# A change to a kernel

A Trainium2 kernel in raw Bass. Each change is traced through the code before it is run; then its result is given, and at the end why.

## The inputs

From the reference program:

~~~python
D_MODEL = 1024
BATCH = 1
SEQ = 1024
DEPTH = 1
DEC_BATCH = 1
DEC_SEQ = 256
PAST_LEN = 128
GRID_W = 64
N_HEADS_NA = 8
HEAD_DIM = 64
NA_WIDTH = N_HEADS_NA * HEAD_DIM
NA_KH = 8
NA_KW = 16
N_FOURIER_GROUPS = 4
FOURIER_GROUP_DIM = 128
FOURIER_WIDTH = N_FOURIER_GROUPS * FOURIER_GROUP_DIM
IN_WIDTH = 3 * NA_WIDTH + FOURIER_WIDTH + 2 * D_MODEL
SPLITS = (NA_WIDTH, 2 * NA_WIDTH, 3 * NA_WIDTH, 3 * NA_WIDTH + FOURIER_WIDTH,
          3 * NA_WIDTH + FOURIER_WIDTH + D_MODEL)
N_EXPERTS = 16
EXPERT_FF = 2048
EC_CAPACITY_FACTOR = 2
RMS_EPS = 1e-6
kernel_name = "hybrid_na_fnet_ec_encoder"
_drawn_inputs = setup_inputs
def setup_inputs(seed: int = 0) -> dict:
    key = jax.random.key(seed)
    ks = jax.random.split(key, 16)
    f32 = jnp.float32
    nrm = lambda k, shape, s: jax.random.normal(k, shape, f32) * s
    return {
        "x_prompt": nrm(ks[0], (BATCH, SEQ, D_MODEL), 1.0),
        "x_sample": nrm(ks[1], (DEC_BATCH, DEC_SEQ, D_MODEL), 1.0),
        "norm1_g": 1.0 + nrm(ks[2], (DEPTH, D_MODEL), 0.02),
        "w_in": nrm(ks[3], (DEPTH, D_MODEL, IN_WIDTH), D_MODEL ** -0.5),
        "q_norm_g": 1.0 + nrm(ks[4], (DEPTH, HEAD_DIM), 0.02),
        "k_norm_g": 1.0 + nrm(ks[5], (DEPTH, HEAD_DIM), 0.02),
        "rpb": nrm(ks[6], (DEPTH, N_HEADS_NA, 2 * NA_KH - 1, 2 * NA_KW - 1), 0.5),
        "w_na_out": nrm(ks[7], (DEPTH, NA_WIDTH, D_MODEL), NA_WIDTH ** -0.5),
        "w_fourier": nrm(ks[8], (DEPTH, FOURIER_WIDTH, D_MODEL), FOURIER_WIDTH ** -0.5),
        "w_out": nrm(ks[9], (DEPTH, D_MODEL, D_MODEL), D_MODEL ** -0.5),
        "norm2_g": 1.0 + nrm(ks[10], (DEPTH, D_MODEL), 0.02),
        "w_router": nrm(ks[11], (DEPTH, D_MODEL, N_EXPERTS), D_MODEL ** -0.5),
        "w_gate_e": nrm(ks[12], (DEPTH, N_EXPERTS, D_MODEL, EXPERT_FF), D_MODEL ** -0.5),
        "w_up_e": nrm(ks[13], (DEPTH, N_EXPERTS, D_MODEL, EXPERT_FF), D_MODEL ** -0.5),
        "w_down_e": nrm(ks[14], (DEPTH, N_EXPERTS, EXPERT_FF, D_MODEL), EXPERT_FF ** -0.5),
    }
def setup_inputs(seed=0):
    import zlib
    import numpy as np
    out = dict(_drawn_inputs(seed))
    spreads = {}
    factors = {'norm1_g': 4.265, 'q_norm_g': 7.334, 'k_norm_g': 8.0, 'norm2_g': 3.862}
    for name, (base, spread) in spreads.items():
        noise = np.random.default_rng([zlib.crc32(name.encode()), seed]).standard_normal(out[name].shape)
        drawn = base * np.exp(spread * noise) if base else spread * noise
        out[name] = __import__('jax').numpy.asarray(drawn.astype(out[name].dtype))
    for name, factor in factors.items():
        out[name] = (out[name] * factor).astype(out[name].dtype)
    return out
~~~

## The kernel

This version passes the check below. Parts that the changes do not touch are left out, as marked.

~~~python
from contextlib import ExitStack
import concourse.bass as bass
import concourse.mybir as mybir
import numpy as np
F32 = mybir.dt.float32
F32R = mybir.dt.float32r
BF16 = mybir.dt.bfloat16
U32 = mybir.dt.uint32
ALU = mybir.AluOpType
ACT = mybir.ActivationFunctionType
AX = mybir.AxisListType
P = 128
D = 1024
KT = D // P
S_PROMPT, S_SAMPLE = 1024, 256
TOK = S_PROMPT + S_SAMPLE
NT = TOK // P
PT_TILES = S_PROMPT // P
CHUNKS = [(0, 512), (512, 512), (1024, 256)]
BANK = 512
GRID = 64
HEADS, DH = 8, 64
NA = HEADS * DH
KH, KW = 8, 16
# ... lines 25 to 29 left out
EXPERTS, FF = 16, 2048
FT = FF // P
CAP_P = 2 * S_PROMPT // EXPERTS
CAP_S = 2 * S_SAMPLE // EXPERTS
CAP = CAP_P + CAP_S
EPS = 1e-6
MASKED = -1e30
S_ROWS = S_SAMPLE // GRID
S_BIAS = 2 * S_ROWS - 2
RPB_H, RPB_W = 2 * KH - 1, 2 * KW - 1
ROWS = S_PROMPT // GRID
# ... lines 41 to 63 left out
def attention_tiles():
    tiles = []
    last = S_PROMPT // P - 1
    for i in range(S_PROMPT // P):
        lo, hi = max(i - 1, 0), min(i + 1, last)
        tiles.append((lo, hi - lo + 1, "all" if i == 0 else "edge" if i == last else "inner"))
    for r in range(0, S_SAMPLE // GRID, 2):
# ... lines 71 to 84 stand in the diff
    with ctx:
        def sem(name):
            return ctx.enter_context(nc.semaphore(name))
        skew = nc.dram_tensor("skew_dram", (HEADS * RPB_H, GRID, SKEW), F32, kind="Internal").ap()
        shifted = nc.dram_tensor("shifted_dram", (HEADS, ROWS, PAD), F32, kind="Internal").ap()
        xn_dram = nc.dram_tensor("xn_dram", (TOK, D), F32, kind="Internal").ap()
        base = -(-nc.sbuf_base // 32) * 32
        cursor = [base]
        def region(nbytes):
            at = cursor[0]
            cursor[0] += -(-nbytes // 32) * 32
            return at
        def at(name, shape, offset, dt=F32):
            return nc.alloc_sbuf_tensor_at(name, shape, dt, offset=offset)
# ... lines 99 to 111 stand in the diff
        eps = put("eps", [P, 1])
        wr_sb = put("wr_sb", [P, KT, EXPERTS])
        ss = put("ss", [P, A_TILES])
        lnv = put("lnv", [P, A_TILES])
        rstd = put("rstd", [P, A_TILES])
        neg_max = put("neg_max", [P, P_SLOTS])
# ... lines 118 to 127 stand in the diff
        ofT_s = put("ofT_s", [P, FG, S_SAMPLE])
        onaT_s_at = region(0)
        onaT_s = put("onaT_s", [P, NA // P, S_SAMPLE])
        lo_at = [region(0)]
        hx_lo[0] = put("hx_lo0", [P, KT, BANK], F32R)
        lo_at.append(region(0))
        hx_lo[1] = put("hx_lo1", [P, KT, BANK], F32R)
        ofT_at = region(0)
        ofT_p = put("ofT_p", [P, FG, S_PROMPT])
        onaT_at = region(0)
        onaT_p = put("onaT_p", [P, NA // P, S_PROMPT])
        Z0 = cursor[0]
        Z = [Z0]
        def z(name, shape, dt=F32):
            t = at(name, shape, Z[0], dt)
            Z[0] += -(-(2 if dt == BF16 else 4) * int(np.prod(shape[1:])) // 32) * 32
            return t
# ... lines 145 to 148 left out
        Z[0] = Z0
# ... lines 150 to 165 left out
        Z[0] = onaT_at
# ... lines 167 to 176 left out
        Z[0] = clear_at + 7 * 1024
# ... lines 178 to 181 left out
        Z[0] = Z0
# ... lines 183 to 195 left out
        Z[0] = parts_at
# ... lines 197 to 203 left out
        Z[0] = clear_at
# ... lines 205 to 209 left out
        Z[0] = Z0
# ... lines 211 to 227 left out
        w_out_sb = [at(f"w_out_sb{h}", [P, 4, D], a) for h, a in enumerate((lo_at[1], ofT_at))]
        w_out_lo = [at(f"w_out_lo{h}", [P, 4, D], a, F32R) for h, a in enumerate((lo_at[1], ofT_at))]
        w_out_hi = [at(f"w_out_hi{h}", [P, 4, D], a, F32R) for h, a in enumerate((hi1_at, onaT_at))]
        m_tok_hi = [at(f"m_tok_hi{u}", [P, KT, P], free_at + 8 * KT * P * u, F32R) for u in range(2)]
        m_tok_lo = [at(f"m_tok_lo{u}", [P, KT, P], free_at + 8 * KT * P * u + 4 * KT * P, F32R) for u in range(2)]
        x_res = [at(f"x_res{u}", [P, D], lo_at[0] + 4 * D * u) for u in range(2)]
        xn = [at(f"xn{u}", [P, D], lo_at[0] + 4 * D * u) for u in range(2)]
        x1 = [at(f"x1_{u}", [P, D], lo_at[0] + 4 * D * (2 + u)) for u in range(2)]
        h2T = [at(f"h2T{u}", [P, KT, P], lo_at[0] + 4 * D * (2 + u)) for u in range(2)]
        log_tok = at("log_tok", [P, NT, EXPERTS], tail_at)
        Z[0] = route_at
        exp_tok = z("exp_tok", [P, NT, EXPERTS])
        aff_tok = z("aff_tok", [P, PT_TILES, EXPERTS])
# ... lines 241 to 265 stand in the diff
        assert Z[0] <= Z0 + 4 * (KT * TOK + KT * D)
        xg_first = at("xg_first", [P, D], Z0 + 4 * (KT * TOK + KT * D) - 4 * 1024 * 3)
        h2T_last = at("h2T_last", [P, KT, P], Z0 + 4 * (KT * TOK + KT * D) - 4 * 1024 * 5)
        act_hl = z("act_hl", [P, FT, 2, CAP], F32R)
        act_b = z("act_b", [P, FT, CAP], BF16)
        x_hl = z("x_hl", [P, KT, 2, CAP], F32R)
        x_b = z("x_b", [P, KT, CAP], BF16)
        x_f = z("x_f", [P, KT, CAP])
        act_f = [z(f"act_f{u}", [P, 2, CAP]) for u in range(2)]
        gu = [z(f"gu{u}", [P, 2, CAP]) for u in range(2)]
        lows = [z("lows0", [P, 2, CAP])]
# ... lines 277 to 283 stand in the diff
        def bank(b, n=BANK, parts=slice(0, P), first=0):
            return ps[parts, b * BANK + first:b * BANK + first + n]
# ... lines 286 to 288 left out
        def hx_hi_tile(t):
            c = t // 4
            first = P * t - CHUNKS[c][0]
            return hx_hi[c][:, :, first:first + P]
        def hx_lo_tile(t):
            c = t // 4
            first = P * t - CHUNKS[c][0]
# ... lines 296 to 300 left out
        def m_tile(t, k0, kn):
            c = t // 4
            first = P * t - CHUNKS[c][0]
# ... lines 304 to 306 left out
        def by_columns(n, c):
            if c == 2:
                return qkvT[:, n, S_PROMPT:TOK]
            half = ROWS // 2
# ... lines 311 to 404 left out
        r_tr = sem("r_tr")
# ... lines 406 to 409 left out
        r_top = sem("r_top")
        raw_loaded = [sem(f"raw_loaded{s}") for s in range(RAW_SLOTS)]
        hi_ready = sem("hi_ready")
# ... lines 413 to 418 left out
        first_idx = sem("first_idx")
        first_x = sem("first_x")
        cols_ready = sem("cols_ready")
# ... lines 422 to 428 stand in the diff
        x_hi_ready = sem("x_hi_ready")
        x_b_ready = sem("x_b_ready")
# ... lines 431 to 437 left out
        act_ready = sem("act_ready")
        down_ready = sem("down_ready")
# ... lines 440 to 445 stand in the diff
            engine.sem_inc(passed, 1)
        def wait_consumed(engine, e, v):
# ... lines 448 to 455 left out
        def raw_half(v):
            c, half = place_of(v)
# ... lines 458 to 468 left out
        def _(sp):
# ... lines 470 to 488 left out
            sp.dma_start(g2_sb[:, :], g2).then_inc(small_loaded, 16)
# ... lines 490 to 500 left out
            def bias_loads(hp):
# ... lines 502 to 507 left out
                for hh in range(2):
                    for ri in range(2):
                        rows = skew[bass.ds((hp * 2 + hh) * RPB_H + (KH - S_ROWS + 1 - ri), S_BIAS), :, :]
                        src = bass.AP(rows.tensor, rows.offset + (GRID - 1),
                                      [[SKEW - 1, GRID], [GRID * SKEW, S_BIAS], [1, GRID]])
                        sp.dma_start(raw_sample[GRID * ri:GRID * ri + GRID, hh, :, :], src).then_inc(b_loaded, 16)
# ... lines 514 to 549 left out
            def expert_load(e, c):
                s = c % RAW_SLOTS
                n = 512 if c < 8 else 256
                w, col = ((w_g, w_u)[c % 2], c // 2 * n) if c < 8 else (w_d, (c - 8) * n)
# ... lines 554 to 571 left out
            def store_xn(t):
                sp.wait_ge(o_xn, t + 1)
                sp.dma_start(xn_dram[ts(t, P), :], xn[t % 2][:, :]).then_inc(xn_stored[t % 2], 16)
# ... lines 575 to 597 left out
            for u in range(2):
                sp.wait_ge(x1_stored[u], 16 * (NT // 2))
# ... lines 600 to 606 stand in the diff
                    if place_of(v)[0] == c:
                        wait_split(sp, e, v)
# ... lines 609 to 617 left out
                wait_chunk_split(EXPERTS - 1, c)
                expert_load(EXPERTS - 1, c + RAW_SLOTS)
# ... lines 620 to 627 stand in the diff
            pool.memset(eps[:, :], EPS).then_inc(eps_ready, 1)
            pool.wait_ge(ident_ready, 1)
            pool.affine_select(out=ident[:, :], in_=ident[:, :], compare_op=ALU.not_equal, fill=1.0,
# ... lines 631 to 636 stand in the diff
            pool.wait_ge(pad_ready, 3)
            pool.dma_start(rpb_pad[:, GRID - KW:GRID - KW + RPB_W], rpb.rearrange("h j x -> (h j) x"))\
# ... lines 639 to 652 left out
            pool.dma_start(shifted, rpb_wide[:, :].rearrange("q (o x) -> q o x", o=1)
                           .broadcast_to([HEADS, ROWS, PAD])).then_inc(skew_stored, 16)
            pool.dma_start(skew, rpb_pad[:, :].rearrange("q (o x) -> q o x", o=1)
                           .broadcast_to([HEADS * RPB_H, GRID, SKEW])).then_inc(skew_stored, 16)
# ... lines 657 to 669 left out
            def mask_bias(hp):
                pool.wait_ge(b_loaded, hp * 16 * BIAS_LOADS + 16 * BIAS_LOADS)
                pool.wait_ge(o_out, hp * NT + 1)
                for hh in range(2):
                    pool.tensor_tensor(bias_near[:, hh, :, :], raw_near[:, hh, :, :].rearrange("p r y -> p y r"),
                                       rows_b, ALU.add).then_inc(b_step, 1)
                    pool.tensor_tensor(bias_sample[:, hh, :, :], raw_sample[:, hh, :, :],
                                       mask_b.broadcast_to([P, S_BIAS, GRID]), ALU.add).then_inc(b_step, 1)
# ... lines 678 to 735 left out
            pool.wait_ge(first_idx, 1)
            pool.tensor_copy(idx_gather[:, 0:1], idx_t[:, 0, 0:1]).then_inc(xg_count, 1)
            pool.wait_ge(m_gate, 6 * KT)
            for u in range(2):
                pool.wait_ge(xn_stored[u], 16 * (PT_TILES // 2))
# ... lines 741 to 755 stand in the diff
                    .then_inc(xg_count, 1)
                pool.wait_ge(xg_count, n + 1)
# ... lines 758 to 771 stand in the diff
                    .then_inc(sc_count, 1)
                pool.wait_ge(sc_count, e * 2 + 2)
                pool.sem_inc(cols_ready, 1)
                if e + 2 < EXPERTS:
                    pool.wait_ge(x_tr, 3 * (e + 2))
                    gather(e + 2)
                pool.wait_ge(y_ready, e * 4 + 5)
# ... lines 779 to 787 stand in the diff
            act.wait_ge(eps_ready, 1)
            def inv_rms(step, n, src, u, length):
                act.wait_ge(step, n + 1)
                act.activation(lnv[:, u:u + 1], src, ACT.Ln, bias=eps[:, 0:1], scale=1.0 / length)\
# ... lines 792 to 794 left out
            def statistics(t):
# ... lines 796 to 798 left out
                inv_rms(a_stat, t * 3, ss[:, u:u + 1], u, D)
# ... lines 800 to 963 left out
            act.wait_ge(x_out, 2)
            act.activation(x_hl[:, :, 0, first_p], x_f[:, :, first_p], ACT.Copy).then_inc(first_x, 1)
            high_part(0, 1, first=True)
            act.activation(x_b[:, :, first_p], x_f[:, :, first_p], ACT.Copy).then_inc(first_x, 1)
            high_part(0, 3, first=True)
            def token_high(n):
                act.wait_ge(x_out, 3 * n + 3)
                act.activation(x_hl[:, :, 0, :], x_f[:, :, :], ACT.Copy).then_inc(x_hi_ready, 1)
                act.activation(x_b[:, :, :], x_f[:, :, :], ACT.Copy).then_inc(x_b_ready, 1)
            act.wait_ge(x_out, 3)
            act.activation(x_hl[:, :, 0, first_s], x_f[:, :, first_s], ACT.Copy).then_inc(x_hi_ready, 1)
            act.wait_ge(first_x, 2)
            act.activation(x_b[:, :, first_s], x_f[:, :, first_s], ACT.Copy).then_inc(x_b_ready, 1)
# ... lines 977 to 1024 left out
        def _(dve):
            dve.sem_inc(o_out, 1)
            dve.sem_inc(lo_dve, LEAD)
            dve.sem_inc(y_ready, 1)
            def times_gain(out, src, gain, inner):
                return dve.tensor_tensor(out, src, gain.rearrange("p (k o) -> p k o", o=1)
                                         .broadcast_to([P, gain.shape[1], inner]), ALU.mult)
# ... lines 1032 to 1039 left out
            dve.tensor_copy(g_row[:, :], ps[:, 6 * BANK:6 * BANK + D]).then_inc(g_ready, 1)
            dve.wait_ge(g_ready, 1)
            def norm(t):
                u = t % A_TILES
                dve.wait_ge(a_stat, t * 3 + 3)
                dve.scalar_tensor_tensor(xn_a[t % A_SLOTS][:, :], x_in[u][:, :], rstd[:, u:u + 1], g_row[:, :],
                                         ALU.mult, ALU.mult).then_inc(a_norm, 1)
# ... lines 1047 to 1065 left out
            for n in range(2):
                sign = 1.0 - 2.0 * n
                dve.tensor_scalar(dft_i[:, n, 0:FD], s_part, sign, None, ALU.mult).then_inc(f_signed, 1)
                dve.tensor_scalar(dft_i[:, n, FD:2 * FD], c_part, -sign, None, ALU.mult).then_inc(f_signed, 1)
            def butterflies(g):
# ... lines 1071 to 1074 left out
                dve.tensor_tensor(f_sum[:, 0, :, :], parts[:, 0:4, :], parts[:, 4:8, :], ALU.add).then_inc(f_first, 1)
# ... lines 1076 to 1087 left out
                dve.tensor_tensor(f_part[:, 0, :], f_pair[:, 0, 0, :], f_pair[:, 0, 1, :], ALU.add).then_inc(f_split, 1)
# ... lines 1089 to 1091 left out
                for n, scale in enumerate((SQRT_HALF, -SQRT_HALF)):
                    dve.scalar_tensor_tensor(f_part[:, 4 + n, :], f_odd[:, 0, :], scale, f_sum[:, 1, 0, :],
                                             ALU.mult, ALU.add).then_inc(f_split, 1)
                    dve.scalar_tensor_tensor(f_part[:, 6 + n, :], f_odd[:, 1, :], scale, f_sum[:, 1, 2, :],
                                             ALU.mult, ALU.add).then_inc(f_split, 1)
# ... lines 1097 to 1104 left out
            def f_outs(g):
                for half in range(2):
                    dve.wait_ge(f_pos, g * 3 + (half + 1))
                    dve.tensor_copy(ofT_p[:, g, :].rearrange("p (b a) -> p a b", a=RADIX)
                                    [:, 4 * half:4 * half + 4, :],
                                    bank(5 + half).rearrange("p (a b) -> p a b", b=P)).then_inc(f_out, 1)
# ... lines 1111 to 1121 left out
            dve.tensor_scalar(qk_g[:, 0:1], qk_g[:, 0:1], DH ** -0.5, None, ALU.mult).then_inc(const_ready, 1)
            dve.wait_ge(const_ready, CONSTS)
            with dve.Fori(0, HEADS // 2) as hp:
# ... lines 1125 to 1146 left out
                def bias_of(j):
                    _, blocks, kind = TILES[j // 2]
# ... lines 1149 to 1154 left out
                    first = S_ROWS - 2 - kind
                    return bias_sample[:, j % 2, first:first + S_ROWS, :]
                def add_bias(j):
# ... lines 1158 to 1164 left out
                    dve.tensor_tensor_reduce(
                        out=p_sb[u][:, 0:nk], in0=bank(4 + j % 4, nk),
                        in1=bias_of(j).rearrange("p r c -> p (r c)"), scale=-1.0, scalar=3.0e38,
                        op0=ALU.add, op1=ALU.min, accum_out=neg_max[:, u:u + 1]).then_inc(s_added, 1)
# ... lines 1169 to 1178 left out
                def attended(t):
                    dve.wait_ge(pv_done, hp * 20 + (2 * t + 2))
                    if t < PT_TILES:
                        out = onaT_p[:, bass.ds(hp, 1), :].rearrange("p o (r c) -> p (o c) r", c=GRID)\
                            [:, TILE_COLS * t:TILE_COLS * t + TILE_COLS, :]
                        src = bank(t % 2, P).rearrange("p (c r) -> p c r", r=ROWS)
                    else:
                        out = onaT_s[:, bass.ds(hp, 1), P * t - S_PROMPT:P * t - S_PROMPT + P]
                        src = bank(t % 2, P).rearrange("p (o n) -> p o n", o=1)
                    dve.tensor_scalar(out, src, 1.0, None, ALU.mult).then_inc(o_out, 1)
# ... lines 1189 to 1212 left out
            def merge(q):
# ... lines 1214 to 1226 left out
                dve.tensor_tensor(mT[c][:, m, :], gated[:, 0:cn], mT[c][:, m, :], ALU.add).then_inc(m_out, 1)
            def token_slice(t, k0=0, kn=KT):
                u = t % 2
                dve.wait_ge(m_out, KT * (t // 4) + k0 + kn)
# ... lines 1231 to 1236 left out
                dve.tensor_scalar(high, tokens, 1.0, None, ALU.mult).then_inc(o_high, 1)
# ... lines 1238 to 1255 left out
            def normed(t):
                u = t % 2
                dve.wait_ge(o_stat, t * 3 + 3)
                dve.tensor_scalar(xn[u][:, :], x1[u][:, :], rstd[:, u:u + 1], None, ALU.mult).then_inc(o_xn, 1)
            def gained(t):
# ... lines 1261 to 1263 left out
                times_gain(h2T[u][:, :, :], ps[:, 2048 + 1024 * u:2048 + 1024 * u + 1024]
                           .rearrange("p (k n) -> p k n", n=P), g2_sb[:, :], P).then_inc(o_h2, 1)
# ... lines 1266 to 1271 left out
            def last_residual(half):
                cols = slice(BANK * half, BANK * half + BANK)
# ... lines 1274 to 1280 left out
            def first_prompt(half):
                k0 = KT // 2 * half
                dve.wait_ge(x_tr, half + 1)
                times_gain(x_f[:, k0:k0 + KT // 2, CAP_S:CAP], bank(half).rearrange("p (k n) -> p k n", n=P),
                           g2_sb[:, k0:k0 + KT // 2], P).then_inc(x_out, 1)
# ... lines 1286 to 1291 left out
            def step(instruction):
                count[0] += 1
                instruction.then_inc(r_dve, 1)
                dve.wait_ge(r_dve, count[0])
# ... lines 1296 to 1307 left out
            def rounds(aff, top, first, last, cap):
                for k in range(8 * first, 8 * last, 8):
                    step(dve.max(top[0][:, k:k + 8], aff[:, :]))
                    step(dve.max_index(top[1][:, k:k + 8], top[0][:, k:k + 8], aff[:, :]))
                    if k + 8 < cap:
# ... lines 1313 to 1319 stand in the diff
                if q == KT - 1:
                    for u in range(2):
# ... lines 1322 to 1347 left out
            for b in range(2):
                tiles = slice(HALF // P * b, HALF // P * (b + 1))
                dve.tensor_tensor(by_list[:, b, :, :], exp_tok[:, tiles, :], over_experts(r_sum[:, tiles]), ALU.mult)\
                   .then_inc(r_aff, 1)
            merge(2 * KT)
            dve.wait_ge(r_tr, 1)
            step(dve.tensor_copy(aff_p[:, :], bank(6, HALF, slice(0, 2 * EXPERTS))))
            done = 0
            for n, more in enumerate((2, 3, 3, 3, 3, 2)):
# ... lines 1357 to 1362 stand in the diff
            step(dve.tensor_copy(sought[:, :, :], columns[:, :, 0:EXPERTS]))
            for t in range(PT_TILES, NT):
                token_slice(t, 0, KT - 1)
            dve.wait_ge(r_tr, 3)
# ... lines 1367 to 1371 left out
            dve.tensor_tensor(gate_t[:, 0, 0:EXPERTS], sought[:, 0, :], turned[:, 0, :], ALU.max)
            step(dve.tensor_scalar(turned[:, 1, :], turned[:, 1, :], float(HALF), None, ALU.add))
# ... lines 1374 to 1376 left out
            dve.tensor_copy(idx_t[:, 0, 0:EXPERTS], sought[:, 1, :]).then_inc(first_idx, 1)
# ... lines 1378 to 1392 left out
            times_gain(h2T_last[:, KT // 2:KT, :], bank(7).rearrange("p (k n) -> p k n", n=P), g2_sb[:, KT // 2:KT], P)\
# ... lines 1394 to 1397 left out
            dve.tensor_tensor(aff_tok_s[:, :, :], exp_tok[:, PT_TILES:NT, :], over_experts(r_sum[:, PT_TILES:NT]),
                              ALU.mult).then_inc(r_aff, 1)
            first_prompt(1)
# ... lines 1401 to 1420 stand in the diff
                   .then_inc(x_ready, 1)
            def gated_rows(e, half):
                p, q = Y_BANKS[half]
# ... lines 1424 to 1431 stand in the diff
            first_low(1, 3)
            dve.wait_ge(x_tr, 3)
            times_gain(x_f[:, :, 0:CAP_S], bank(7, KT * CAP_S).rearrange("p (k n) -> p k n", n=CAP_S), g2_sb[:, :], CAP_S)\
                .then_inc(x_out, 1)
            dve.wait_ge(x_hi_ready, 1)
            dve.wait_ge(first_x, 3)
            dve.tensor_tensor(x_hl[:, :, 1, 0:CAP_S], x_f[:, :, 0:CAP_S], x_hl[:, :, 0, 0:CAP_S].bitcast(F32),
                              ALU.subtract).then_inc(x_ready, 1)
            first_low(3, 4)
            for e in range(EXPERTS):
                def split(v):
                    low_part(dve, e, v, lo_dve)
                def add_lows(j):
                    dve.wait_ge(low_ready, e * FT + (j + 1))
                    dve.tensor_tensor(gu[j % 2][:, :, :], gate_up(2 * (j % GU_PAIRS))[:, :, 0:CAP], lows[j % 2][:, :, :],
                                      ALU.add).then_inc(gu_added, 1)
                def gated_up(j):
# ... lines 1449 to 1451 left out
                    dve.tensor_tensor(act_f[j // 2 % 2][:, j % 2, :], silu[j % 2][:, :], gu[j % 2][:, 1, :],
                                      ALU.mult).then_inc(act_f_ready, 1)
                def act_low(pair):
                    pairs = slice(2 * pair, 2 * pair + 2)
                    dve.wait_ge(act_hi_ready, e * 8 + (pair + 1))
                    dve.tensor_tensor(act_hl[:, pairs, 1, :], act_f[pair % 2][:, :, :],
# ... lines 1458 to 1466 stand in the diff
                        add_lows(2 * step - 1)
                        split(ahead(step)[0])
# ... lines 1469 to 1486 left out
                for d in range(0, KT, 2):
# ... lines 1488 to 1495 left out
                    if d == 4:
                        dve.wait_ge(cols_ready, e + 2)
# ... lines 1498 to 1500 left out
        def _(pe):
# ... lines 1502 to 1550 left out
            def f_channels(g):
# ... lines 1552 to 1557 left out
                for pair in range(NT // 2):
# ... lines 1559 to 1563 left out
                    for slot in (2 * pair, 2 * pair + 1):
                        src = (real + samples)[slot]
# ... lines 1566 to 1568 left out
            def f_positions(g):
                mix = f_mix[g % 2]
                pe.wait_ge(f_mixed, g * 5 + 5)
                for half in range(2):
                    if g >= 1:
                        pe.wait_ge(f_out, g * 3 + (half - 2))
# ... lines 1575 to 1600 left out
            with pe.Fori(0, HEADS // 2) as hp:
# ... lines 1602 to 1628 left out
                def scores(j):
                    t, hh = j // 2, j % 2
                    first, blocks, _ = TILES[t]
                    part = slice(DH * hh, DH * hh + DH)
                    if j >= 4:
                        pe.wait_ge(s_added, hp * 20 + (j - 3))
                    pe.matmul(bank(4 + j % 4, P * blocks), qkvT[part, 0, P * t:P * t + P],
                              qkvT[part, 1, P * first:P * (first + blocks)], start=True, stop=True).then_inc(s_ready, 1)
# ... lines 1637 to 1646 left out
                def attend(t):
                    first, blocks, _ = TILES[t]
# ... lines 1649 to 1653 left out
                    for k in range(blocks):
                        for hh in range(2):
                            part = slice(DH * hh, DH * hh + DH)
# ... lines 1657 to 1709 left out
            def turn(t):
# ... lines 1711 to 1759 left out
            for q in range(2 * KT + 1, 3 * KT):
                gate_sums(q, 0)
                if q == 2 * KT + 1:
# ... lines 1763 to 1766 left out
                    op.then_inc(r_tr, 1)
                if q == 3 * KT - 1:
                    pe.wait_ge(r_top, 1)
# ... lines 1770 to 1772 left out
                    op.then_inc(r_tr, 1)
                gate_sums(q, 1)
                if q == 3 * KT - 1:
                    pe.wait_ge(r_half, 1)
                    pe.wait_ge(anti_ready, 2)
                    pe.matmul(bank(7, 2 * EXPERTS), anti[:, :], half_2[:, :, :].rearrange("p a n -> p (a n)"),
                              start=True, stop=True).then_inc(r_tr, 1)
# ... lines 1780 to 1803 left out
            pe.wait_ge(gathered, 16)
            for half in range(2):
                for k in range(KT // 2 * half, KT // 2 * (half + 1)):
                    op = pe.transpose(ps[:, P * k:P * k + P], xg_first[:, P * k:P * k + P], ident[:, :])
                op.then_inc(x_tr, 1)
            pe.wait_ge(x_out, 2)
            pe.wait_ge(r_aff, 3)
            for a in range(NT - PT_TILES):
# ... lines 1812 to 1837 stand in the diff
                    pe.matmul(out, unit(w_hi, v)[:, k, cols], hl[:, k, :, :].rearrange("p a n -> p (a n)"),
                              start=k == 0, stop=False)
            def low_sums(out, n, v, cols, b, part):
                for k in part:
                    op = pe.matmul(out[:, CAP:2 * CAP], unit(w_lo, v)[:, k, cols], b[:, k, :],
                                   start=False, stop=k == n - 1)
                return op
            def tile_high(e, j):
                cols = slice(P * (j % 2), P * (j % 2) + P)
# ... lines 1847 to 1851 left out
            def tile_low(e, j, n):
                cols = slice(P * (j % 2), P * (j % 2) + P)
# ... lines 1854 to 1856 left out
                return low_sums(bank(2 * (j % GU_PAIRS) + n, 2 * CAP), KT, v, cols, x_b, range(KT))
# ... lines 1858 to 1863 left out
            def back(e, d):
                (p, q), col = Y_BANKS[d // 4], P * (d % 4)
# ... lines 1866 to 1878 stand in the diff
            first_tile(0)
            for e in range(EXPERTS):
                for j in range(1, FT):
# ... lines 1882 to 1885 left out
                    elif e:
# ... lines 1887 to 1929 left out
                if e + 1 < EXPERTS:
                    pe.wait_ge(x_ready, e + 2)
                    pe.wait_ge(x_b_ready, e + 2)
                    pe.wait_ge(y_ready, e * 4 + 3)
# ... lines 1934 to 1974 left out
~~~

## The check

Each version is built for the chip and then run in the instruction-level simulator with its race detector on. The run must end, and the outputs must be finite and agree with the reference within bounds. A version can fail by a data race, a semaphore race, a deadlock, NaN or inf, wrong values, a read of memory that it has not written, or a refusal by the build. The simulator fills memory that was never written with NaN and refuses most reads of bytes that still belong to an earlier tile.

## Change 1, to the kernel above

~~~diff
--- before.py
+++ after.py
@@ -71,14 +71,16 @@
         tiles.append((PT_TILES, 2, r))
     return tiles
 TILES = attention_tiles()
-X_PARTS = ((6, 0, 3), (7, 3, 3), (6, 6, 2))
+X_PARTS = ((6, 0, 3), (7, 3, 4), (6, 7, 1))
+X_TURNS = ("s0", 0, 1, 2, 3, 4, 5, 6, "s1", 7)
+QUAD = 4
 D_FIRST = FT - 4
 X_STEPS = (6, 7)
 Y_BANKS = ((0, 1), (6, 7))
 GU_PAIRS = 3
 DOWN_BANKS = (2, 3, 4, 5)
 def turns_of(j):
-    return range(j - 5, j - 4) if 5 <= j < 11 else range(2 * j - 16, 2 * j - 14) if j >= 11 else range(0)
+    return range(j - 6, j - 5) if j >= 6 else range(0)
 def build(nc, x, g1, w_in, q_g, k_g, rpb, w_na, w_fo, w_out, g2, w_r, w_g, w_u, w_d,
           dft_c, pos_c, pos_s, spos_c, spos_s, col_mask, y):
     ctx = ExitStack()
@@ -99,13 +101,11 @@
         def put(name, shape, dt=F32):
             return at(name, shape, region(4 * int(np.prod(shape[1:]))), dt)
         ident = put("ident", [P, P])
-        early_at = region(0)
         head_ones = put("head_ones", [P, P])
         pair_ones = put("pair_ones", [P, P], F32R)
         mask_sb = put("mask_sb", [P, GRID])
         rpb_pad = put("rpb_pad", [HEADS * RPB_H, SKEW])
         row_mask = put("row_mask", [P, ROWS])
-        assert region(0) - early_at >= 8 * CAP
         g1_sb = put("g1_sb", [P, KT])
         g2_sb = put("g2_sb", [P, KT])
         qk_g = put("qk_g", [P, 2])
@@ -118,10 +118,11 @@
         row_sum = put("row_sum", [P, P_SLOTS])
         row_rec = put("row_rec", [P, P_SLOTS])
         gate_t = put("gate_t", [P, 2, EXPERTS + 1])
-        idx_t = put("idx_t", [P, 2, EXPERTS + 1], U32)
+        idx_t = put("idx_t", [P, 3, EXPERTS + 1], U32)
         gate_now = put("gate_now", [P, 2])
-        idx_gather = put("idx_gather", [P, 2], U32)
-        idx_scatter = put("idx_scatter", [P, 2], U32)
+        idx_gather = put("idx_gather", [P, 3], U32)
+        idx_scatter = put("idx_scatter", [P, 3], U32)
+        quad_rows = put("quad_rows", [EXPERTS, QUAD])
         H0 = region(0)
         hx_lo = {2: put("hx_lo2", [P, KT, S_SAMPLE], F32R)}
         ofT_s_at = region(0)
@@ -241,25 +242,28 @@
         aff_tok_s = z("aff_tok_s", [P, NT - PT_TILES, EXPERTS])
         r_max = z("r_max", [P, NT])
         r_sum = z("r_sum", [P, NT])
+        aff_p_at = Z[0]
         aff_p = z("aff_p", [2 * EXPERTS, HALF])
         aff_s = z("aff_s", [EXPERTS, S_SAMPLE])
         top_p = [z("top_vp", [2 * EXPERTS, CAP_P]), z("top_ip", [2 * EXPERTS, CAP_P], U32)]
         top_p.append(z("top_fp", [2 * EXPERTS, CAP_P]))
-        top_s = [z("top_vs", [EXPERTS, CAP_S]), z("top_is", [EXPERTS, CAP_S], U32), z("top_fs", [EXPERTS, CAP_S])]
+        top_s = [z("top_vs", [EXPERTS, CAP_S]), z("top_is", [EXPERTS, CAP_S], U32)]
+        rows_s = z("rows_s", [EXPERTS, CAP_S, QUAD])
+        gates_s = at("gates_s", [EXPERTS, CAP_S, QUAD], aff_p_at)
         anti = z("anti", [P, P])
         half_2 = z("half_2", [P, 2, EXPERTS])
         turned = z("turned", [P, 2, EXPERTS])
         from_1 = z("from_1", [P, EXPERTS])
         sought = z("sought", [P, 2, EXPERTS])
-        sample_at = z("sample_at", [CAP_S, EXPERTS])
         assert Z[0] <= route_at + 4 * KT * S_SAMPLE
         Z[0] = H0
         raw = [at(f"raw{s}", [P, KT * 512], H0 + 4 * KT * 512 * place) for s, place in enumerate((0, 2, 3, 1))]
         Z[0] += RAW_SLOTS * 4 * KT * 512
         xg_p = z("xg_p", [P, D])
-        xg_s = z("xg_s", [P, D])
+        xg_s = z("xg_s", [P, 2, P])
+        yT = z("yT", [P, CAP, QUAD])
         ye_p = z("ye_p", [P, D])
-        ye_s = z("ye_s", [CAP_S, D])
+        ye_s = z("ye_s", [P, 2, P])
         assert Z[0] <= Z0
         w_hi = [z(f"w_hi{s}", [P, KT * 256], F32R) for s in range(UNIT_SLOTS)]
         w_lo = [z(f"w_lo{s}", [P, KT * 256], BF16) for s in range(UNIT_SLOTS)]
@@ -277,7 +281,6 @@
         lows_at = Z[0]
         lows.append(z("lows1", [P, 2, CAP]))
         y_low = [at(f"y_low{u}", [P, CAP], lows_at + 4 * CAP * u) for u in range(2)]
-        yT = [at(f"yT{u}", [P, CAP], early_at + 4 * CAP * u) for u in range(2)]
         silu = [z(f"silu{u}", [P, CAP]) for u in range(2)]
         assert Z[0] <= nc.sbuf_usable_end
         ps = ctx.enter_context(nc.psum_tensor("ps", [P, 8 * BANK], F32))
@@ -422,7 +425,6 @@
         anti_ready = sem("anti_ready")
         r_half = sem("r_half")
         gathered = sem("gathered")
-        xs_cleared = sem("xs_cleared")
         scattered = sem("scattered")
         x_tr = sem("x_tr")
         x_out = sem("x_out")
@@ -440,6 +442,8 @@
         y_low_ready = sem("y_low_ready")
         yT_ready = sem("yT_ready")
         y_tr = sem("y_tr")
+        ys_tr = sem("ys_tr")
+        quad_ready = sem("quad_ready")
         y_ready = sem("y_ready")
         pool_passed, dve_passed, sp_passed = sem("pool_passed"), sem("dve_passed"), sem("sp_passed")
         def apart(engine, passed):
@@ -600,7 +604,7 @@
                 sp.wait_ge(xn_stored[u], 16 * (NT // 2))
             sp.wait_ge(o_tr, NT)
             sp.wait_ge(o_log, NT)
-            sp.wait_ge(gathered, 32)
+            sp.wait_ge(gathered, 48)
             expert_load(0, RAW_SLOTS - 1)
             def wait_chunk_split(e, c):
                 for v in range(UNITS):
@@ -620,8 +624,8 @@
             for u in range(2):
                 sp.wait_ge(x1_stored[u], 16 * (NT // 2))
                 sp.wait_ge(xn_stored[u], 16 * (NT // 2))
-            sp.wait_ge(gathered, 32 * EXPERTS)
-            sp.wait_ge(scattered, 32 * EXPERTS)
+            sp.wait_ge(gathered, 48 * EXPERTS)
+            sp.wait_ge(scattered, 48 * EXPERTS)
         @block.gpsimd
         def _(pool):
             pool.memset(ident[:, :], 0.0).then_inc(ident_ready, 1)
@@ -631,6 +635,8 @@
                                base=0, pattern=[[-1, P]], channel_multiplier=1).then_inc(ident_ready, 1)
             pool.memset(idx_t[:, :, :], 0).then_inc(const_ready, 1)
             pool.memset(gate_t[:, :, :], 0.0).then_inc(const_ready, 1)
+            for i in range(QUAD):
+                pool.memset(quad_rows[:, i:i + 1], float(KT * S_PROMPT + i)).then_inc(quad_ready, 1)
             pool.memset(rpb_pad[:, :], 0.0).then_inc(pad_ready, 1)
             pool.memset(rpb_wide[:, :], 0.0).then_inc(pad_ready, 1)
             pool.memset(row_mask_1[:, :], 0.0).then_inc(pad_ready, 1)
@@ -741,15 +747,16 @@
             pool.wait_ge(xg_count, 1)
             pool.indirect_dma_start(xg_first[:, :], None, xn_dram[0:S_PROMPT, :],
                                     bass.IndirectOffsetOnAxis(idx_gather[:, 0:1], 0)).then_inc(gathered, 16)
+            xn_rows = xn_dram.rearrange("t (k c) -> (t k) c", c=P)
+            y_rows = y.rearrange("t (k c) -> (t k) c", c=P)
             pool.wait_ge(o_mm, NT)
-            pool.memset(xg_s[:, :], 0.0).then_inc(xs_cleared, 1)
-            pool.wait_ge(xs_cleared, 1)
             for u in range(2):
                 pool.wait_ge(xn_stored[u], 16 * (NT // 2))
                 pool.wait_ge(x1_stored[u], 16 * (NT // 2))
-            pool.wait_ge(first_idx, 2)
-            pool.indirect_dma_start(xg_s[0:CAP_S, :], None, xn_dram,
-                                    bass.IndirectOffsetOnAxis(idx_gather[0:CAP_S, 1:2], 0)).then_inc(gathered, 16)
+            for h in range(2):
+                pool.wait_ge(first_idx, 2 + h)
+                pool.indirect_dma_start(xg_s[:, h, :], None, xn_rows,
+                                        bass.IndirectOffsetOnAxis(idx_gather[:, 1 + h:2 + h], 0)).then_inc(gathered, 16)
             pool.wait_ge(cols_ready, 1)
             def gather(n):
                 pool.tensor_copy(idx_gather[:, :], idx_t[:, :, bass.ds(n, 1)].rearrange("p a b -> p (a b)"))\
@@ -758,14 +765,15 @@
                 apart(pool, pool_passed)
                 pool.indirect_dma_start(xg_p[:, :], None, xn_dram,
                                         bass.IndirectOffsetOnAxis(idx_gather[:, 0:1], 0)).then_inc(gathered, 16)
-                pool.indirect_dma_start(xg_s[0:CAP_S, :], None, xn_dram,
-                                        bass.IndirectOffsetOnAxis(idx_gather[0:CAP_S, 1:2], 0))\
-                    .then_inc(gathered, 16)
+                for h in range(2):
+                    pool.indirect_dma_start(xg_s[:, h, :], None, xn_rows,
+                                            bass.IndirectOffsetOnAxis(idx_gather[:, 1 + h:2 + h], 0))\
+                        .then_inc(gathered, 16)
             pool.wait_ge(x_tr, 3)
             gather(1)
             for e in range(EXPERTS):
                 if e:
-                    pool.wait_ge(scattered, 32 * e)
+                    pool.wait_ge(scattered, 48 * e)
                 pool.tensor_copy(idx_scatter[:, :], idx_t[:, :, bass.ds(e, 1)].rearrange("p a b -> p (a b)"))\
                     .then_inc(sc_count, 1)
                 pool.tensor_copy(gate_now[:, :], gate_t[:, :, bass.ds(e, 1)].rearrange("p a b -> p (a b)"))\
@@ -779,9 +787,10 @@
                 apart(pool, pool_passed)
                 pool.indirect_dma_start(y, bass.IndirectOffsetOnAxis(idx_scatter[:, 0:1], 0), ye_p[:, :], None,
                                         compute_op=ALU.add).then_inc(scattered, 16)
-                pool.indirect_dma_start(y, bass.IndirectOffsetOnAxis(idx_scatter[0:CAP_S, 1:2], 0),
-                                        ye_s[:, :], None, compute_op=ALU.add).then_inc(scattered, 16)
-            pool.wait_ge(scattered, 32 * EXPERTS)
+                for h in range(2):
+                    pool.indirect_dma_start(y_rows, bass.IndirectOffsetOnAxis(idx_scatter[:, 1 + h:2 + h], 0),
+                                            ye_s[:, h, :], None, compute_op=ALU.add).then_inc(scattered, 16)
+            pool.wait_ge(scattered, 48 * EXPERTS)
         @block.scalar
         def _(act):
             act.preload_act_table_set("natural_log_exp_and_others")
@@ -1313,7 +1322,8 @@
                         step(dve.match_replace(aff[:, :], top[0][:, k:k + 8], aff[:, :], -1.0))
                 if 8 * last == cap:
                     dve.wait_ge(r_dve, count[0])
-                    dve.tensor_copy(top[2][:, :], top[1][:, :]).then_inc(r_top, 1)
+            def four_times(a):
+                return a[:, :].rearrange("e (j o) -> e j o", o=1).broadcast_to([EXPERTS, CAP_S, QUAD])
             for u in range(2):
                 split_low(0, u)
             for q in range(2 * KT - 1):
@@ -1357,6 +1367,7 @@
                 rounds(aff_p, top_p, done, done + more, CAP_P)
                 done += more
                 merge(2 * KT + 1 + n)
+            dve.tensor_copy(top_p[2][:, :], top_p[1][:, :]).then_inc(r_top, 1)
             dve.wait_ge(r_tr, 2)
             columns = bank(6, 4 * EXPERTS).rearrange("p (a n) -> p a n", n=2 * EXPERTS)
             dve.tensor_copy(half_2[:, :, :], columns[:, :, EXPERTS:2 * EXPERTS]).then_inc(r_half, 1)
@@ -1401,20 +1412,34 @@
             dve.wait_ge(r_tr, 4)
             step(dve.tensor_copy(aff_s[:, :], bank(0, S_SAMPLE, slice(0, EXPERTS))))
             rounds(aff_s, top_s, 0, CAP_S // 8, CAP_S)
+            dve.wait_ge(quad_ready, QUAD)
+            dve.scalar_tensor_tensor(rows_s[:, :, :], four_times(top_s[1]), float(KT),
+                                     quad_rows[:, :].rearrange("e (o i) -> e o i", o=1)
+                                     .broadcast_to([EXPERTS, CAP_S, QUAD]), ALU.mult, ALU.add).then_inc(r_top, 1)
+            dve.tensor_copy(gates_s[:, :, :], four_times(top_s[0])).then_inc(r_top, 1)
             dve.wait_ge(r_tr, 5)
-            dve.tensor_scalar(idx_gather[0:CAP_S, 1:2], bank(1, 1, slice(0, CAP_S), EXPERTS), float(S_PROMPT), None,
-                              ALU.add).then_inc(first_idx, 1)
-            step(dve.tensor_scalar(sample_at[:, :], bank(1, EXPERTS, slice(0, CAP_S), EXPERTS),
-                                   float(S_PROMPT), None, ALU.add))
-            dve.tensor_copy(gate_t[0:CAP_S, 1, 0:EXPERTS], bank(1, EXPERTS, slice(0, CAP_S)))
-            dve.tensor_copy(idx_t[0:CAP_S, 1, 0:EXPERTS], sample_at[:, :]).then_inc(cols_ready, 1)
+            rows = bank(1, EXPERTS)
+            for h in range(2):
+                dve.tensor_scalar(idx_gather[:, 1 + h:2 + h], rows[:, 0:1], float(QUAD * h), None, ALU.add)\
+                   .then_inc(first_idx, 1)
+            for h in range(2):
+                dve.tensor_scalar(idx_t[:, 1 + h, 0:EXPERTS], rows, float(QUAD * h), None, ALU.add)
+            dve.wait_ge(r_tr, 6)
+            dve.tensor_copy(gate_t[:, 1, 0:EXPERTS], bank(2, EXPERTS)).then_inc(cols_ready, 1)
             def expert_tokens(n, part):
                 b, k0, kn = X_PARTS[part]
                 dve.wait_ge(x_tr, 3 * n + part + 1)
                 if part == 0 and n:
                     dve.wait_ge(x_b_ready, n)
-                times_gain(x_f[:, k0:k0 + kn, :], bank(b, kn * CAP).rearrange("p (k n) -> p k n", n=CAP),
-                           g2_sb[:, k0:k0 + kn], CAP).then_inc(x_out, 1)
+                first = 0
+                if part != 1:
+                    h = part // 2
+                    times_gain(x_f[:, QUAD * h:QUAD * h + QUAD, 0:CAP_S],
+                               bank(b, P).rearrange("p (k n) -> p k n", n=CAP_S),
+                               g2_sb[:, QUAD * h:QUAD * h + QUAD], CAP_S)
+                    first = P
+                times_gain(x_f[:, k0:k0 + kn, CAP_S:CAP], bank(b, kn * P, first=first).rearrange("p (k n) -> p k n", n=P),
+                           g2_sb[:, k0:k0 + kn], P).then_inc(x_out, 1)
             def token_low(n):
                 dve.wait_ge(x_hi_ready, n + 1)
                 dve.tensor_tensor(x_hl[:, :, 1, :], x_f[:, :, :], x_hl[:, :, 0, :].bitcast(F32), ALU.subtract)\
@@ -1424,8 +1449,8 @@
                 cols = slice(BANK * half, BANK * half + BANK)
                 dve.wait_ge(y_tr, e * KT + (4 * half + 4))
                 dve.tensor_scalar(ye_p[:, cols], bank(p), gate_now[:, 0:1], None, ALU.mult).then_inc(y_ready, 1)
-                dve.tensor_scalar(ye_s[:, cols], bank(q, BANK, slice(0, CAP_S)), gate_now[0:CAP_S, 1:2], None,
-                                  ALU.mult).then_inc(y_ready, 1)
+                dve.wait_ge(ys_tr, e * 2 + (half + 1))
+                dve.tensor_scalar(ye_s[:, half, :], bank(q, P), gate_now[:, 1:2], None, ALU.mult).then_inc(y_ready, 1)
             dve.wait_ge(first_x, 1)
             dve.tensor_tensor(x_hl[:, :, 1, CAP_S:CAP], x_f[:, :, CAP_S:CAP], x_hl[:, :, 0, CAP_S:CAP].bitcast(F32),
                               ALU.subtract).then_inc(first_x, 1)
@@ -1458,9 +1483,10 @@
                                       act_hl[:, pairs, 0, :].bitcast(F32), ALU.subtract).then_inc(act_ready, 1)
                 def add_y_lows(d):
                     dve.wait_ge(y_low_ready, e * KT + (d + 1))
-                    if d >= 2:
-                        dve.wait_ge(y_tr, e * KT + (d - 1))
-                    dve.tensor_tensor(yT[d % 2][:, :], bank(DOWN_BANKS[d % 4], CAP), y_low[d % 2][:, :], ALU.add)\
+                    if d >= QUAD:
+                        dve.wait_ge(y_tr, e * KT + (d - QUAD + 1))
+                        dve.wait_ge(ys_tr, e * 2 + 1)
+                    dve.tensor_tensor(yT[:, :, d % QUAD], bank(DOWN_BANKS[d % 4], CAP), y_low[d % 2][:, :], ALU.add)\
                        .then_inc(yT_ready, 1)
                 for step in range(8):
                     if step:
@@ -1812,26 +1838,31 @@
                 op = pe.transpose(bank(0, P, slice(0, EXPERTS), P * a), aff_tok_s[:, a, :], ident[:, :])
             op.then_inc(r_tr, 1)
             pe.wait_ge(r_top, 2)
-            for n, src in enumerate((top_s[0], top_s[2])):
-                op = pe.transpose(bank(1, EXPERTS, slice(0, CAP_S), EXPERTS * n), src[:, :],
-                                  ident[0:EXPERTS, 0:EXPERTS])
-            op.then_inc(r_tr, 1)
+            pe.transpose(bank(1, EXPERTS), rows_s[:, :, :].rearrange("e j i -> e (j i)"), ident[0:EXPERTS, 0:EXPERTS])\
+              .then_inc(r_tr, 1)
+            pe.wait_ge(r_top, 3)
+            pe.transpose(bank(2, EXPERTS), gates_s[:, :, :].rearrange("e j i -> e (j i)"), ident[0:EXPERTS, 0:EXPERTS])\
+              .then_inc(r_tr, 1)
+            def by_quads(out):
+                return out.rearrange("p (i j) -> p j i", j=CAP_S)
             def expert_turn(n, i):
-                k, sample = i // 2, i % 2 == 0
-                part = k // 3
-                b, k0, _ = X_PARTS[part]
-                col = CAP * (k - k0)
+                turn = X_TURNS[i]
                 if i == 0:
-                    pe.wait_ge(gathered, 32 * (n + 1))
+                    pe.wait_ge(gathered, 48 * (n + 1))
                     if n:
                         pe.wait_ge(y_ready, n * 4 - 3)
-                if i == 2 * X_PARTS[2][1]:
+                if turn == "s1":
                     pe.wait_ge(x_out, 3 * n + 1)
-                if sample:
-                    pe.transpose(bank(b, P, first=col), xg_s[:, P * k:P * k + P], ident[:, :])
+                if turn == "s0":
+                    pe.transpose(by_quads(bank(6, P)), xg_s[:, 0, :], ident[:, :])
+                elif turn == "s1":
+                    pe.transpose(by_quads(bank(6, P)), xg_s[:, 1, :], ident[:, :])
                 else:
-                    op = pe.transpose(bank(b, P, first=col + CAP_S), xg_p[:, P * k:P * k + P], ident[:, :])
-                    if k in (2, 5, 7):
+                    part = 0 if turn < 3 else 1 if turn < 7 else 2
+                    b, k0, _ = X_PARTS[part]
+                    op = pe.transpose(bank(b, P, first=P * (turn - k0) + (0 if part == 1 else P)),
+                                      xg_p[:, P * turn:P * turn + P], ident[:, :])
+                    if turn in (2, 6, 7):
                         op.then_inc(x_tr, 1)
             def high_sums(out, v, cols, hl, part):
                 for k in part:
@@ -1866,13 +1897,14 @@
                 pe.wait_ge(yT_ready, e * KT + (d + 1))
                 if d == 4 and e + 1 < EXPERTS:
                     pe.wait_ge(x_out, 3 * e + 6)
-                pe.transpose(bank(p, P, first=col), yT[d % 2][:, CAP_S:CAP], ident[:, :])
-                pe.transpose(bank(q, P, slice(0, CAP_S), col), yT[d % 2][:, 0:CAP_S], ident[:, :])\
-                  .then_inc(y_tr, 1)
+                pe.transpose(bank(p, P, first=col), yT[:, CAP_S:CAP, d % QUAD], ident[:, :]).then_inc(y_tr, 1)
+                if d % QUAD == QUAD - 1:
+                    pe.transpose(bank(q, P), yT[:, 0:CAP_S, :].rearrange("p j i -> p (j i)"), ident[:, :])\
+                      .then_inc(ys_tr, 1)
             pe.sem_inc(down_ready, KT)
-            pe.wait_ge(gathered, 32)
-            for k in range(KT):
-                op = pe.transpose(bank(7, P, first=CAP_S * k), xg_s[:, P * k:P * k + P], ident[:, :])
+            pe.wait_ge(gathered, 48)
+            for h in range(2):
+                op = pe.transpose(by_quads(bank(7, P, first=P * h)), xg_s[:, h, :], ident[:, :])
             op.then_inc(x_tr, 1)
             pe.wait_ge(x_ready, 1)
             pe.wait_ge(x_b_ready, 1)
~~~

### Trace

1. Inventory, in diff order.
- Constants: `X_PARTS` becomes (6,0,3), (7,3,4), (6,7,1); `X_TURNS` has ten entries; `turns_of` yields one turn per j from 6.
- SBUF: `early_at` goes; `idx_t`, `idx_gather`, `idx_scatter` gain a third column; `quad_rows` is new.
- Route area: `rows_s` is new, `gates_s` aliases `aff_p`, `top_fs` and `sample_at` go. `xg_s` and `ye_s` become [P,2,P]; `yT` becomes [P,CAP,QUAD].
- Semaphores: `xs_cleared` goes; `ys_tr` and `quad_ready` come; `gathered` and `scattered` move by 48 per expert.
- Pool: four memsets, two sample gathers and two sample scatters of 128 short rows.
- DVE: `top_p[2]` copy moves after the merges; `rows_s`, `gates_s`, `expert_tokens`, `gated_rows`, `add_y_lows` change.
- PE: transposes into banks 1 and 2, `by_quads`, turns into banks 6 and 7, and one sample transpose per half in `back`.

2. Space. `Z0 - H0` is 8192+4096+4096+16384*4 = 81920 bytes. From H0 the expert buffers take 65536+4096+1024+2560+4096+1024 = 78336, so that assert holds. The route area is 1408 (tokens, max, sum) +2048+1024+1536+256+512+512+128+128+64+128 = 7744, against 8192. Before H0, `idx_t` grows from 160 to 224 bytes and `quad_rows` takes 32; the other index tiles stay at 32. So everything after Z0 moves by 96 bytes.
The final total needs `UNIT_SLOTS` and `SKEW`, which are left out. With the largest possible six slots it is 81920+73728+52480 = 208128 plus H0's offset of nearly 4 KB. That stays about 1 KB under 208 KiB if `sbuf_base` is small, so the growth probably fits.

3. Is a row index right? `rows_s[e,j,i]` = 8*top + 8192 + i. Token 1024+top, piece i is row (1024+top)*8+i of `xn_rows`. Adding 4h gives piece 4h+i. The largest is 8192+2040+7 = 10239 of 10240 rows, exact in fp32. `(j i)` has 128 entries, so the transpose output is [128,16] in bank 1, read as `rows`. In bounds.

4. Do the route writes arrive before their readers? `quad_ready` reaches 4 before DVE reads it. `step` waits after each round, so `top_s` is complete. `r_top` is 1 for prompts, 2 for `rows_s`, 3 for `gates_s`; PE waits 2 and 3 and raises `r_tr` to 5 and 6, which DVE awaits. `gates_s` overwrites `aff_p`, whose last access was a DVE `step` that was awaited.

5. Does moving the `top_p[2]` copy lock anything? Groups are 2+3+3+3+3+2 = 16 rounds, with merges 17 through 22 between. PE waits `r_top` 1 only at q = 23, after its sums for 22. `merge(22)` does not need that increment, so there is no cycle.

6. Is bank 2 free for the gate transpose? The code that evacuated it earlier is left out; the visible order has DVE past the last residual work and `first_prompt(1)` before `gates_s` is ready. Afterwards PE writes the gate/up banks only from `first_tile(0)`, behind `x_ready` 1. DVE raises that after reading banks 1 and 2, and the Trainium skill's TensorE page gives VectorE a strict FIFO queue.

7. First sample gather. `xg_s` is now filled on all 128 partitions by each gather, so the vanished memset leaves no NaN. The earlier use of those bytes as `w_out_hi` is closed by `pool.wait_ge(o_mm, NT)`. Could sample gathers satisfy `gathered` 16 early? They need `first_idx` 2, which follows `first_prompt(1)`, which needs `x_tr` 2, which needs the first gather. Then all 48 are awaited, never a partial value. Column 2 of `idx_gather` is disjoint from column 1 and has its own wait of 3.

8. Layout of x. Input row 4j+i becomes column 4j+i; `by_quads` walks j outside, i inside, so it lands at 32i+j. For expert 0 in bank 7 that is 128h+32i+j = 32(4h+i)+j, which the (k n) view with n=32 reads. For later experts, s0 takes bank 6 columns 0:128 and turns 0 to 2 take 128:512; turns 3 to 6 fill bank 7; s1 and turn 7 take bank 6 0:256. `expert_tokens` reads exactly these. The output is fp32, so the narrow-transpose pairing in the Trainium skill's PSUM page does not apply.

9. Turn timing, n = e+1. i runs 0 at j=6 to 9 at j=15. `x_tr` rises at turns 2, 6, 7: j = 9, 13, 15. Previously those were j = 10, 13, 15. s1 at j=14 waits `x_out` 3n+1, the same j where the old wait stood. Bank 6 is consumed before being overwritten. `gather(e+2)` waits `x_tr` 3(e+2), which follows both sample transposes. No new cycle appears.

10. Layout of y. `yT[c,j,i]` flattened (j i) gives output row 4j+i, matching the scatter rows and the quadrupled gates. Half 0 goes to bank 1, half 1 to bank 7. Bank p is gated after `y_tr` 8e+4 or 8e+8, bank q after `ys_tr` 2e+1 or 2e+2. `y_ready` still rises four per expert, so 4e+5 and 4e+3 remain correct.

11. Can `add_y_lows(4)` deadlock? It needs back(3), which needs only `yT_ready` 4 of that expert. Even if PE had issued down tiles through 7 first, bank reuse there needs tile 3, already added. For d=4 the wait on `ys_tr` 2e+1 protects the four planes. For the next expert's d=0 to 3, `gated_rows(e,1)` has waited `y_tr` 8e+8 and `ys_tr` 2e+2 on the same queue.

12. Is plane d+1 written while PE reads plane d? Yes: DVE can write `yT[:, :, 1]` while PE reads `yT[:, CAP_S:CAP, 0]`. The words are interleaved but distinct, so this is no overlap by bytes. Only a detector by bounding range would object, and the Trainium skill does not say.

13. Scatter. Within one DMA the 128 rows are distinct because the tokens are distinct, which meets the DMA page's warning about repeated destinations. The three DMAs name disjoint rows. The next expert's wait on 48e precedes its `cols_ready`, and `ye_*` rewriting is behind `cols_ready` e+2.

14. Weighing. No fault follows from the printed lines. The riskiest new access is the shared `yT`, closed by the `ys_tr` wait in `add_y_lows` and by `gated_rows`. Smaller risks are the unseen earlier users of bank 2, the builder's view of a three-dimensional transpose output, and the thin space margin. The forecast is a pass.

Verdict before the run: it passes the check (chance of passing: 77 in 100).

### Result

The version failed with a data race.

~~~text
RaceCondition: Single-core race (core 0)
WRITE(w_hi0_220) without proper synchronization with prior op READ(w_out_hi1_178) which is PE instruction #4258, but this WRITE is only synchronized with PE instructions through #4215.
Prior Instruction I-14553 :  PE Matmult out=[dt.float32@ps_set:[[4096, 128], [1, 512]]] in=[dt.float32r@w_out_hi1_178_set+3072:[[4096, 128], [1, 512]], dt.float32r@m_tok_hi0_179_set+896:[[1024, 128], [1, 128]]] start_tensor_calc=False stop_tensor_calc=False tile_size=(128, 128) tile_position=(0, 0) 
Current Instruction I-3392 : ACT Activation wait:S[raw_loaded0]>=16 out=[dt.float32r@w_hi0_220_set:[[2048, 128], [1, 2048]]] in=[dt.float32@raw0_211_set:[[4096, 128], [512, 8], [1, 256]], 0, 1, 0] func=ActivationFunctionType.Copy  update:S[hi_ready]++1
~~~

## Trying a fix

ACT writes `w_hi0` after waiting only for `raw_loaded0`, while PE instruction #4258 reads `w_out_hi1`; ACT is ordered only through PE #4215. `onaT_p` and `w_out_hi1` fill the 16384 bytes from `onaT_at`, which is H0+65536, to Z0, H0+81920. The old `xg_p`, `xg_s`, `ye_p`, `ye_s` filled them too, so `w_hi0` began at Z0. The new `xg_s`, `yT` and `ye_s` lines end at H0+78336, and `w_hi` continues there: `w_hi0` covers the last 3584 bytes, elements 3200 to 4095, of `w_out_hi1`. The read from element 3072, 512 long, reaches 3583. `assert Z[0] <= Z0` permits the gap. A repair must start the weight slots at Z0 again; a wait in ACT would leave every later buffer displaced.

~~~diff
--- before.py
+++ after.py
@@ -266,4 +266,5 @@
         ye_s = z("ye_s", [P, 2, P])
         assert Z[0] <= Z0
+        Z[0] = Z0
         w_hi = [z(f"w_hi{s}", [P, KT * 256], F32R) for s in range(UNIT_SLOTS)]
         w_lo = [z(f"w_lo{s}", [P, KT * 256], BF16) for s in range(UNIT_SLOTS)]
~~~

The reset puts `w_hi0` past the end of `w_out_hi1` and gives every later expert buffer its old offset from Z0. The end rises by 3584 bytes over the failing build, to 96 bytes above the passing kernel, so the usable-end assert is the first risk. Hidden behind this fault may be a race on the interleaved `yT`, on bank 2, or between the longer use of the route tables and the weight slots. The visible waits order most of these. Chance of passing: 76 in 100.

The patched version passed the check.

The run confirms that `Z[0] = Z0` removes the overlap and that the enlarged layout still fits; the patched version was not run on a chip. None of the races the forecast feared was reported in this run, though that does not prove the left-out orderings. The word "must" in the forecast was too strong: ordering the writes to the shared bytes after the last reads of `w_out_hi1` would remove this race too. The patch cures the fault: it adds no wait and keeps the whole change, giving up only the 3584 bytes of packing below `Z0`.

## Why change 1 failed

SBUF bytes that two tensors share need an order between their users where at least one of them writes; for these two instructions disjoint SBUF bytes need none. Before the change the expert buffers filled the space exactly up to `Z0`, though no line set the cursor there, and that placement alone kept `w_hi0` off `w_out_hi1`. A chip is exposed too: the Trainium skill's architecture overview calls unsynchronised access to the same memory by independent engines a real hazard, and expert weights could replace output-projection weights.

The trace in hindsight. Step 2 went wrong. It computed 78336 against 81920, closed with "so that assert holds", and then wrote that "everything after Z0 moves by 96 bytes". It assumed that the cursor stood at `Z0` when `w_hi` was allocated, but no line between the assert and `w_hi = [z(` set it there. The gap of 3584 bytes that its own numbers give was the downward shift, and its sum of 208128 is too large by the same amount for this version; it fits the patched version. Step 14, "No fault follows from the printed lines", rests on that slip, and its worry about a thin margin pointed away from the gap. Steps 6 and 7 looked at reuse of bank 2 and `xg_s`, but no step asked who last used the bytes that `w_hi0` had newly acquired.

To carry over. When a change shrinks buffers on a running cursor and only `<=` is asserted at a boundary, recompute the start of the next allocation, and check the ordering against every alias of the bytes it now covers.
